# A change to a kernel

A Trainium2 kernel in raw Bass. Each change is traced through the code before it is run; then its result is given, and at the end why.

## The inputs

From the reference program:

~~~python
D_MODEL = 1024
BATCH = 1
SEQ = 512
DEPTH = 2
DEC_BATCH = 8
DEC_SEQ = 4
PAST_LEN = 1024
PAGE_SIZE = 128
N_MIXERS = 2
N_SSM_LAYERS = (DEPTH + 1) // 2
N_ATTN_LAYERS = DEPTH // 2
SSM_GROUP = 16
SSM_GROUPS = D_MODEL // SSM_GROUP
SSM_STATE = 64
SWA_GROUPS = ((128, 1), (512, 4), (2048, 16))
N_SWA_GROUPS = len(SWA_GROUPS)
SWA_HEADS = 8
SWA_HEAD_DIM = 64
SWA_WIDTH = SWA_HEADS * SWA_HEAD_DIM
Q_BLOCK = 128
N_MEM = 256
MEM_HEADS = 4
MEM_HEAD_DIM = D_MODEL // MEM_HEADS
D_FF = -(-8 * D_MODEL // (3 * 256)) * 256
RMS_EPS = 1e-6
LOG_STEP_MIN = math.log(1e-3)
LOG_STEP_MAX = math.log(1e-1)
kernel_name = 'hybrid_s5_dilated_swa_memxattn_step'
~~~

The reference program's inputs, by name, type and shape:

~~~text
x_prompt: float32 [1, 512, 1024]
x_sample: float32 [8, 4, 1024]
mem_prompt: float32 [1, 256, 1024]
state_ssm_re: float32 [1, 8, 64, 64]
state_ssm_im: float32 [1, 8, 64, 64]
cache_swa0_k: float32 [1, 8, 128, 8, 64]
cache_swa0_v: float32 [1, 8, 128, 8, 64]
cache_swa1_k: float32 [1, 8, 512, 8, 64]
cache_swa1_v: float32 [1, 8, 512, 8, 64]
cache_swa2_k: float32 [1, 8, 1024, 8, 64]
cache_swa2_v: float32 [1, 8, 1024, 8, 64]
cache_mem_k: float32 [2, 8, 256, 4, 256]
cache_mem_v: float32 [2, 8, 256, 4, 256]
norm_mix_g: float32 [2, 1024]
norm_mem_g: float32 [2, 1024]
norm_memin_g: float32 [2, 1024]
norm_ffn_g: float32 [2, 1024]
ssm_lambda_re: float32 [1, 64, 64]
ssm_lambda_im: float32 [1, 64, 64]
ssm_b_re: float32 [1, 64, 64, 16]
ssm_b_im: float32 [1, 64, 64, 16]
ssm_c_re: float32 [1, 64, 16, 64]
ssm_c_im: float32 [1, 64, 16, 64]
ssm_d: float32 [1, 1024]
ssm_log_step: float32 [1, 64]
ssm_w_glu: float32 [1, 1024, 1024]
ssm_b_glu: float32 [1, 1024]
attn_w_qkv: float32 [1, 1024, 4608]
attn_q_norm_g: float32 [1, 3, 64]
attn_k_norm_g: float32 [1, 3, 64]
attn_w_o: float32 [1, 512, 1024]
mem_w_q: float32 [2, 1024, 1024]
mem_w_kv: float32 [2, 1024, 2048]
mem_q_norm_g: float32 [2, 256]
mem_k_norm_g: float32 [2, 256]
mem_w_o: float32 [2, 1024, 1024]
ffn_w_in: float32 [2, 1024, 5632]
ffn_w_out: float32 [2, 2816, 1024]
~~~

## The kernel

This version passes the check below. Parts that the changes do not touch are left out, as marked.

~~~python
from contextlib import ExitStack
import numpy as np
import concourse.bass as bass
from concourse import mybir
F32 = mybir.dt.float32
F32R = mybir.dt.float32r
I32 = mybir.dt.int32
ALU = mybir.AluOpType
ACT = mybir.ActivationFunctionType
AX = mybir.AxisListType.X
P = 128
D = 1024
KT = D // P
SEQ, DB, DS = 512, 8, 4
NS = DB * DS
T = SEQ + NS
HT = T // 2
NM, MH, MD = 256, 4, 256
G, GC, GS = 64, 16, 64
CH = 8
NC = SEQ // CH
NCC = NC + DB
GP = G // 2
NB, BG = 4, 8
# ... lines 25 to 29 left out
EPS = 1e-6
BIG = -1e30
UW = 11 * RUNIT
def hybrid_step(nc, a, o):
    with ExitStack() as ctx:
        names = {}
        def S(name):
            if name not in names:
                names[name] = ctx.enter_context(nc.semaphore(name))
            return names[name]
# ... lines 40 to 42 left out
            def did(self, ins, sem=None):
                sem = sem or self.own
                ins.then_inc(S(sem), 1)
                self.n[sem] = self.n.get(sem, 0) + 1
                self.last = (sem, self.n[sem])
            def settle(self):
                if self.last:
                    self.e.wait_ge(S(self.last[0]), self.last[1])
            def need(self, sem, value):
                self.e.wait_ge(S(sem), value)
# ... lines 53 to 60 left out
        ones = sb("ones", P)
        epst = sb("epst", 1)
# ... lines 63 to 66 left out
        mKT0 = sb("mKT", 2 * KT * NM)
        mV0 = sb("mV", 2 * 2 * D)
        mKT = mKT0[:].rearrange("p (l f m) -> p l f m", l=2, f=KT)
        mV = mV0[:].rearrange("p (l c n) -> p l c n", l=2, c=2)
        rstd = sb("rstd", T)
        AR = 26944
        arena = sb("arena", AR)
# ... lines 74 to 76 left out
            def take(self, n, pat=None, **kw):
                v = self.b[:, self.at:self.at + n]
                self.at += n
                assert self.at <= self.size, (self.at, self.size)
                return v.rearrange(pat, **kw) if pat else v
        items, units = {}, {}
        held, uses, turn_of, newest = set(), [0] * 8, [0], [0]
        def item(*key):
            while turn_of[0] % 8 in held:
                turn_of[0] += 1
            bank = turn_of[0] % 8
            turn_of[0] += 1
            items[key] = newest[0] = bank + 8 * uses[bank]
            uses[bank] += 1
# ... lines 91 to 123 left out
        def filled(key, ins):
            ins.then_inc(S(f"bank_full{items[key] % 8}"), 1)
        def full(L, key):
            n = items[key]
            L.e.wait_ge(S(f"bank_full{n % 8}"), n // 8 + 1)
            return ps[:, n % 8, :]
        def free(L, key, ins):
            n = items[key]
            ins.then_inc(S(f"bank_free{n % 8}"), 1)
            L.last = (f"bank_free{n % 8}", n // 8 + 1)
        def landed(e, key):
            n = items[key]
            e.wait_ge(S(f"bank_free{n % 8}"), n // 8 + 1)
# ... lines 137 to 142 left out
        for i in range(2):
            item("par", i)
        for f in range(KT):
# ... lines 146 to 154 stand in the diff
            ends()
            if 1 <= j <= 4:
                item("mkT", l, j - 1)
        def plan_memkv(l, last=8):
            for f in range(KT // 2):
# ... lines 160 to 171 stand in the diff
            if k in (0, 1):
                plan_kv(0, 6 + k, 0)
            if k + 1 < NB:
                plan_four("U", k + 1)
                plan_four("Q", k + 1)
            plan_four("Y", k, (0, 1))
            if k + 1 < NB:
                plan_four("W", k + 1)
            plan_four("Y", k, (2, 3))
            if k + 1 < NB:
                plan_four("K", k + 1)
# ... lines 183 to 337 left out
        A = Space(arena, AR)
        x8 = A.take(CH * 256, "p (s n) -> p s n", s=CH)
        ub = A.take(CH * 256, "p (g s c) -> p g s c", g=16, s=CH)
        Ub = A.take(16 * NCC, "p (g n) -> p g n", g=16)
        CAr = A.take(BG * 9 * GC, "p (g t c) -> p g t c", g=BG, t=9)
        CAi = A.take(BG * 9 * GC, "p (g t c) -> p g t c", g=BG, t=9)
        QBr = A.take(BG * CH * GC, "p (g s c) -> p g s c", g=BG, s=CH)
# ... lines 345 to 351 stand in the diff
        Rr = A.take(GP * NC, "p (g n) -> p g n", g=GP)
        Ri = A.take(GP * NC, "p (g n) -> p g n", g=GP)
        Sr = A.take(BG * (NC + 1), "p (g n) -> p g n", g=BG)
        Si = A.take(BG * (NC + 1), "p (g n) -> p g n", g=BG)
        Bb = A.take(2 * GP * GC, "p (i g c) -> p i g c", i=2, g=GP)
        Ct = A.take(2 * GP * GC, "p (i g c) -> p i g c", i=2, g=GP)
        h0 = A.take(2 * GP * DB, "p (i g b) -> p i g b", i=2, g=GP)
        ws = A.take(2 * GP * DB, "p (i g b) -> p i g b", i=2, g=GP)
        tA = A.take(1024)
        tB = A.take(1024)
        apw = A.take(2 * 9 * GP, "p (i t g) -> p i t g", i=2, t=9)
        arev = A.take(2 * 8 * GP, "p (i t g) -> p i t g", i=2, t=8)
# ... lines 364 to 370 stand in the diff
        CA = [(CAr, CAi), (A.take(BG * 9 * GC, "p (g t c) -> p g t c", g=BG, t=9),
                           ring[:, KT * RUNIT + CH * 256:KT * RUNIT + CH * 256 + BG * 9 * GC]
                           .rearrange("p (g t c) -> p g t c", g=BG, t=9))]
        yb = ring[:, KT * RUNIT:KT * RUNIT + CH * 256].rearrange("p (s n) -> p s n", s=CH)
        CA1_END = KT * RUNIT + CH * 256 + BG * 9 * GC
        D0 = rstd[:, 0:BG * NC].rearrange("p (g n) -> p g n", g=BG)
        craw = E0.take(2 * 4 * P, "p (i t n) -> p i t n", i=2, t=4)
        braw = E0.take(2 * GP * GC, "p (i g c) -> p i g c", i=2, g=GP)
# ... lines 379 to 381 left out
        lstep = E0.take(2)
        drow = E0.take(2 * GC)
        grep = E0.take(CH * GC, "p (s c) -> p s c", s=CH)
# ... lines 385 to 390 stand in the diff
        mkg, kk, pt = mk[:, 0:2 * MD], mk[:, 2 * MD:2 * MD + 1024], mk[:, 2 * MD + 1024:]
        Uq = [[Ub[:, 4 * i:4 * i + 4, :] for i in range(4)],
              [x.rearrange("p (g n) -> p g n", g=4) for x in
               [kk[:, 4 * NCC * i:4 * NCC * i + 4 * NCC] for i in range(3)] + [ring[:, CA1_END:CA1_END + 4 * NCC]]]]
# ... lines 395 to 423 left out
        def sp_params(sp):
# ... lines 425 to 431 left out
                sp.dma_start(prow[79:82, i * SD:(i + 1) * SD], a["attn_k_norm_g"][0]).then_inc(q, 16)
            sp.dma_start(lrow[0:GP, 0, :], a["ssm_lambda_re"][0].rearrange("(g r) p -> g (r p)", r=2)).then_inc(q, 16)
            sp.dma_start(lrow[0:GP, 1, :], a["ssm_lambda_im"][0].rearrange("(g r) p -> g (r p)", r=2)).then_inc(q, 16)
# ... lines 435 to 440 stand in the diff
                for t in range(2):
                    sp.dma_start(hraw[:, 2 * i + t, :], v[P * t:P * t + P]).then_inc(q, 16)
            for i, name in enumerate(("ssm_c_re", "ssm_c_im")):
# ... lines 444 to 453 left out
        def act_loads(sc):
            sc.dma_start(mnat, a["mem_prompt"][0].rearrange("(c p) n -> p c n", p=P)).then_inc(S("ld_mem"), 16)
            sc.dma_start(xnat, a["x_prompt"][0].rearrange("(t p) n -> p t n", p=P)).then_inc(S("ld_x"), 16)
            sc.dma_start(xsn[0:NS], a["x_sample"].rearrange("b t n -> (b t) n")).then_inc(S("ld_x"), 16)
# ... lines 458 to 477 stand in the diff
                landed(sp, ("K", k, 2 * hf + 1))
                if hf == 0 and k > 0:
                    landed(sp, ("Y", k - 1, 3))
                for s in range(CH):
                    c = (CH - 1 - s) * GC
                    sp.dma_start(Tt[GC * s:GC * s + GC, 8 * hf:8 * hf + 8, :],
                                 Kp[hf][:, :, c:c + P]).then_inc(S(f"toep{hf}"), 16)
        def pool_consts(L):
# ... lines 486 to 491 left out
            L.did(nc.gpsimd.memset(ones[:], 1.0))
            L.settle()
# ... lines 494 to 499 stand in the diff
            L.did(nc.gpsimd.memset(Si[:, :, 0:1], 0.0), "consts_ready")
        def vec(L):
            v = nc.vector
            def tt(out, x, y, op, sem=None, dep=True):
                if dep:
                    L.settle()
                L.did(v.tensor_tensor(out, x, y, op), sem)
            def ts(out, x, s1, s2, op0, op1=None, sem=None, dep=True):
                if dep:
                    L.settle()
                if op1 is None:
                    L.did(v.tensor_scalar(out, x, s1, None, op0), sem)
                else:
                    L.did(v.tensor_scalar(out, x, s1, s2, op0, op1), sem)
# ... lines 514 to 521 left out
            def recip(out, x, sem=None):
                L.settle()
                L.did(v.reciprocal(out, x), sem)
# ... lines 525 to 535 left out
        def v_exp(L, out, x, n, r, ii):
            L.ts(r, x, 88.0, -87.0, ALU.min, ALU.max)
            L.ts(n, r, 1.0 / float(np.log(2.0)), MAGIC, ALU.mult, ALU.add)
            L.ts(n, n, -MAGIC, None, ALU.add)
            L.stt(r, n, -LN2H, r, ALU.mult, ALU.add)
            L.stt(r, n, -LN2L, r, ALU.mult, ALU.add)
            f = [1.0]
            for k in range(1, 9):
                f.append(f[-1] / k)
            L.ts(out, r, f[8], f[7], ALU.mult, ALU.add)
            for k in range(6, -1, -1):
                L.tt(out, out, r, ALU.mult)
                L.ts(out, out, f[k], None, ALU.add)
            L.ts(ii, n, 127.0, float(2 ** 23), ALU.add, ALU.mult)
            L.tt(out, out, ii.bitcast(F32), ALU.mult)
# ... lines 551 to 576 left out
        def v_params_early(L):
            L.need("ld_par", 16 * N_PAR)
            L.cp(lrow[0:GP, 2, :].rearrange("g (r p) -> g r p", r=2),
                 lstep[0:GP, :].unsqueeze(2).to_broadcast([GP, 2, GS]), dep=False)
            L.cp(grep[0:G], drow[0:G, GC:].unsqueeze(1).to_broadcast([G, CH, GC]), "par_rows", dep=False)
        def v_params_turned(L):
            b = full(L, ("par", 0))
            free(L, ("par", 0), nc.vector.tensor_copy(gcol[:, 0:82], b[:, 0:82]))
            b = full(L, ("par", 1))
            lr, li, st = [prm[:, i] for i in range(3)]
            L.cp(lr, b[:, 0:GP], dep=False)
            L.cp(li, b[:, GP:2 * GP], dep=False)
            L.cp(st, b[:, 2 * GP:3 * GP], dep=False)
            L.cp(gainU, b[:, 96:160], dep=False)
            free(L, ("par", 1), nc.vector.tensor_copy(Dd[0:GC], b[0:GC, 160:224]))
        def v_states_turned(L):
            b = full(L, ("par", 2))
            for i in range(2):
                L.did(nc.vector.tensor_copy(h0[:, i].rearrange("p g b -> p b g"),
                                            b[:, 256 * i:256 * i + 256].rearrange("p (b g) -> p b g", b=DB)))
            free(L, ("par", 2), nc.vector.memset(tA[:, 0:1], 0.0))
# ... lines 598 to 606 stand in the diff
            v_sincos(L, sn, cs, th, t1, t2, t3)
        def v_powers(L):
            mg, sn, cs = [prm[:, i] for i in (4, 5, 6)]
# ... lines 610 to 612 left out
            L.tt(apw[:, 0, 1], mg, cs, ALU.mult)
            L.tt(apw[:, 1, 1], mg, sn, ALU.mult)
            for k in (1, 2, 4):
                w = tA[:, 0:k * GP].rearrange("p (t g) -> p t g", t=k)
                w2 = tB[:, 0:k * GP].rearrange("p (t g) -> p t g", t=k)
                L.cmul(apw[:, 0, k + 1:2 * k + 1], apw[:, 1, k + 1:2 * k + 1],
                       apw[:, 0, 1:k + 1], apw[:, 1, 1:k + 1],
                       apw[:, 0, k].unsqueeze(1).to_broadcast([P, k, GP]),
                       apw[:, 1, k].unsqueeze(1).to_broadcast([P, k, GP]), w, w2)
# ... lines 622 to 624 left out
        def v_bbar(L):
            lr, li = prm[:, 0], prm[:, 1]
            t1, t2, t3, fr, fi = [prm[:, i] for i in range(7, 12)]
# ... lines 628 to 648 left out
        def v_decay(L):
            mg, sn, cs, t1, t2, t3 = [prm[:, i] for i in range(4, 10)]
            for _ in range(3):
                L.tt(mg, mg, mg, ALU.mult)
            def square():
                L.tt(t1, cs, cs, ALU.mult)
                L.tt(t2, sn, sn, ALU.mult)
                L.tt(t3, cs, sn, ALU.mult)
                L.tt(cs, t1, t2, ALU.subtract)
                L.ts(sn, t3, 2.0, None, ALU.mult)
            for _ in range(3):
                square()
        def v_rotations(L, j0, j1):
            cs, sn, t1, t2, t3 = [prm[:, i] for i in (6, 5, 7, 8, 9)]
            def square():
                L.tt(t1, cs, cs, ALU.mult)
                L.tt(t2, sn, sn, ALU.mult)
                L.tt(t3, cs, sn, ALU.mult)
                L.tt(cs, t1, t2, ALU.subtract)
                L.ts(sn, t3, 2.0, None, ALU.mult)
            if j0 == 0:
                L.settle()
                L.did(nc.vector.memset(Rr[:, :, 0:1], 1.0))
                L.did(nc.vector.memset(Ri[:, :, 0:1], 0.0))
            for j in range(j0, j1):
                k = 1 << j
                w = tA[:, 0:k * GP].rearrange("p (g n) -> p g n", g=GP)
# ... lines 676 to 684 stand in the diff
            else:
                landed(L.e, ("Q", k - 1, 3))
# ... lines 687 to 693 stand in the diff
                R = [arev[:, i, :, G4].rearrange("p t g -> p g t").unsqueeze(3).to_broadcast([P, 4, CH, GC])
                     for i in range(2)]
                L.settle()
                L.did(g.tensor_tensor(QBr[:, g4], R[0], B[0], ALU.mult))
                L.settle()
                L.did(g.tensor_tensor(t, R[1], B[1], ALU.mult))
                L.settle()
                L.did(g.tensor_tensor(QBr[:, g4], QBr[:, g4], t, ALU.subtract))
                L.settle()
                L.did(g.tensor_tensor(QBi[:, g4], R[0], B[1], ALU.mult))
                L.settle()
                L.did(g.tensor_tensor(t, R[1], B[0], ALU.mult))
                L.settle()
                L.did(g.tensor_tensor(QBi[:, g4], QBi[:, g4], t, ALU.add), "qb_ready" if q else None)
        def v_ca(L, k):
# ... lines 709 to 715 left out
            for t0, t1 in ((0, 5), (5, 9)):
                n = t1 - t0
                w = tA[:, 0:BG * n * GC].rearrange("p (g t c) -> p g t c", g=BG, t=n)
                c0, c1, a0, a1 = [x[:, :, t0:t1] for x in (C[0], C[1], R[0], R[1])]
                o0, o1 = CAr[:, :, t0:t1], CAi[:, :, t0:t1]
                L.tt(o0, c0, a0, ALU.mult, dep=(t0 == 0))
                L.tt(w, c1, a1, ALU.mult)
                L.tt(o0, o0, w, ALU.subtract)
                L.tt(o1, c0, a1, ALU.mult, dep=False)
                L.tt(w, c1, a0, ALU.mult)
                L.settle()
                L.did(nc.vector.scalar_tensor_tensor(out=o1.rearrange("p g t c -> p g (t c)"),
                                                     in0=o1.rearrange("p g t c -> p g (t c)"), scalar=-1.0,
# ... lines 729 to 749 stand in the diff
        def v_turned(L, k):
            if k == 1:
                L.need("mk_out", 16 * 4)
            for i in range(4):
                b = full(L, ("U", k, i))
                g0 = 16 * k + 4 * i
                free(L, ("U", k, i), nc.vector.tensor_tensor(
                    Uq[k % 2][i], b[:, 0:4 * NCC].rearrange("p (g n) -> p g n", g=4),
                    gainU[:, g0:g0 + 4].unsqueeze(2).to_broadcast([P, 4, NCC]), ALU.mult))
            for i in (0, 2):
                b = full(L, ("Q", k, i))
                free(L, ("Q", k, i), nc.vector.tensor_copy(
                    Qt[:, i // 2, 4 * (i % 2):4 * (i % 2) + 4].rearrange("p g n -> p (g n)"), b[:, :]))
        def v_states(L, k):
# ... lines 764 to 769 stand in the diff
            def taps(h):
                if k > 0:
                    L.need(f"toep{h}", 16 * CH * k)
# ... lines 773 to 780 left out
            L.cp(D0, prm[:, 4, gs].unsqueeze(2).to_broadcast([P, BG, NC]))
            L.settle()
            L.did(nc.vector.memset(D0[:, :, 0:1], 0.0))
            W = [full(L, ("W", k, i))[:, 0:4 * NCC].rearrange("p (g n) -> p g n", g=4) for i in range(4)]
# ... lines 785 to 794 left out
                free(L, ("W", k, 2 * q), nc.vector.tensor_copy(ws[:, 0, G4], wr[:, :, NC:]))
                free(L, ("W", k, 2 * q + 1), nc.vector.tensor_copy(ws[:, 1, G4], wi[:, :, NC:]))
# ... lines 797 to 836 left out
        def a_yT(L, k):
            s = nc.scalar
            for f in range(2):
                for q in range(2):
# ... lines 841 to 843 left out
                    ins = s.activation(hT[:, ft, 0:SEQ].rearrange("p (c s) -> p s c", s=CH)[:, 4 * q:4 * q + 4],
                                       v4[:, :, 0:NC], ACT.Copy)
                    if q == 0:
                        free(L, ("yT", k, f, q), ins)
                    else:
                        L.did(ins)
                        free(L, ("yT", k, f, q), s.activation(
                            hT[:, ft, SEQ:].rearrange("p (b s) -> p s b", s=DS), v4[:, :, NC:], ACT.Copy))
        def a_stats_mem(L):
            s = nc.scalar
            L.need("ld_mem", 16)
            for c in range(8):
                L.settle()
                L.did(s.activation(scr[:], mnat[:, c // 4, 256 * (c % 4):256 * (c % 4) + 256], ACT.Square,
                                   accum_out=mss[:, c:c + 1]))
            L.settle()
# ... lines 860 to 883 stand in the diff
            L.settle()
            L.did(nc.gpsimd.tensor_tensor(skip, ident[0:GC, 0:GC].unsqueeze(1).to_broadcast([GC, 16, GC]),
                                          Dd[0:GC, 16 * k:16 * k + 16].unsqueeze(2).to_broadcast([GC, 16, GC]),
                                          ALU.mult), "skip_ready")
        def pe_setup(pe):
# ... lines 889 to 892 left out
            b = fill(pe, ("par", 0))
            filled(("par", 0), t.transpose(b[:, 0:82], prow[0:82, :], ident[0:82, 0:82]))
            b = fill(pe, ("par", 1))
            for i in range(3):
                t.transpose(b[:, GP * i:GP * i + GP], lrow[0:GP, i, :], ident[0:GP, 0:GP])
            t.transpose(b[:, 96:160], grep[0:G].rearrange("p s c -> p (s c)"), ident[0:G, 0:G])
            filled(("par", 1), t.transpose(b[0:GC, 160:224], drow[0:G, 0:GC], ident[0:G, 0:G]))
            pe.wait_ge(S("ld_x"), 32)
            for f in range(KT):
                b = fill(pe, ("xT", f))
                for q in range(4):
                    ins = t.transpose(b[:, P * q:P * q + P], xnat[:, q, P * f:P * f + P], ident[:])
                filled(("xT", f), ins)
            for f2 in range(2):
                b = fill(pe, ("xsT", f2))
                for f in range(4):
# ... lines 909 to 914 stand in the diff
                ins = t.transpose(b[:, P * i:P * i + P], hraw[:, i, :], ident[:])
            filled(("par", 2), ins)
            for i in range(2):
                b = fill(pe, ("cT", i))
                for q in range(4):
# ... lines 920 to 928 stand in the diff
                                                         b[:, 0:4 * NS].rearrange("p (f n) -> p f n", f=4), ACT.Copy))
        def pe_uq(pe, k):
            t = nc.tensor
            pe.wait_ge(S("x8_used"), k + 1)
            for i in range(4):
                b = fill(pe, ("U", k, i))
                for g in range(4):
                    ins = t.transpose(b[:, NCC * g:NCC * g + NCC],
                                      ub[0:NCC, 4 * i + g].rearrange("p s c -> p (s c)"), ident[0:NCC, 0:NCC])
                filled(("U", k, i), ins)
            pe.wait_ge(S("qb_ready"), k + 1)
            for i in range(4):
                b = fill(pe, ("Q", k, i))
# ... lines 942 to 975 left out
        def pe_y(pe, k, i2):
# ... lines 977 to 981 left out
            pe.wait_ge(S(f"toep{i2}"), 16 * CH * (k + 1))
# ... lines 983 to 1055 left out
        kraw = kk[:, 0:512].rearrange("p (c n) -> p c n", c=2)
        kout = kk[:, 512:1024].rearrange("p (c n) -> p c n", c=2)
        st = sb("st", 64)
        def mT(l):
            return (memT, memT1)[l]
        def v_mem_norm(L):
            L.need("mss_ready", 1)
            L.did(nc.vector.tensor_reduce(mss[:, 8:10], mss[:, 0:8].rearrange("p (c k) -> p c k", c=2), AX, ALU.add))
            L.ts(mss[:, 8:10], mss[:, 8:10], 1.0 / D, EPS, ALU.mult, ALU.add, sem="mss_ms")
            L.need("mss_sqrt", 1)
            L.recip(mss[:, 8:10], mss[:, 8:10])
            L.settle()
            for c in range(2):
                L.did(nc.vector.tensor_scalar(mnat[:, c], mnat[:, c], mss[:, 8 + c:9 + c], None, ALU.mult),
                      "mnat_ready" if c else None)
        def pe_memkv(pe, l, last=8):
            t = nc.tensor
            pe.wait_ge(S("mnat_ready"), 1)
            for f2 in range(KT // 2):
                b = fill(pe, ("memT", l, f2))
                for q in range(4):
                    f, c = 2 * f2 + q // 2, q % 2
                    ins = t.transpose(b[:, P * q:P * q + P], mnat[:, c, P * f:P * f + P], ident[:])
                filled(("memT", l, f2), ins)
            for f2 in range(KT // 2):
                landed(pe, ("memT", l, f2))
            for j in range(last):
                pe_kv(pe, l, j)
        def pe_kv(pe, l, j):
            t = nc.tensor
            b = fill(pe, ("kv", l, j))
            uready(pe, ("kv", l, j))
            w = uslot(("kv", l, j), KT)
            for c in range(2):
                for k in range(KT):
                    ins = t.matmul(b[:, 256 * c:256 * c + 256], mT(l)[:, k, P * c:P * c + P], w[:, k, :],
                                   start=(k == 0), stop=(k == KT - 1))
            filled(("kv", l, j), ins)
            if 1 <= j <= 4:
                pe.wait_ge(S("mk_ready"), 4 * l + j)
                b = fill(pe, ("mkT", l, j - 1))
                for q in range(4):
                    ins = t.transpose(b[:, P * q:P * q + P], kout[:, q % 2, P * (q // 2):P * (q // 2) + P], ident[:])
                filled(("mkT", l, j - 1), ins)
        def a_value(L, l, jj):
            b = full(L, ("kv", l, 4 + jj))
            free(L, ("kv", l, 4 + jj), nc.scalar.activation(
                mV[:, l, :, 256 * jj:256 * jj + 256], b[:, :].rearrange("p (c n) -> p c n", c=2), ACT.Copy))
        def a_memkv(L, l, last=8):
            s = nc.scalar
            if l == 0:
                landed(L.e, ("par", 0))
            for f2 in range(KT // 2):
                b = full(L, ("memT", l, f2))
                L.did(s.activation(mT(l)[:, 2 * f2], b[:, 0:256], ACT.Copy, scale=g_memin(l, 2 * f2)))
                free(L, ("memT", l, f2), s.activation(mT(l)[:, 2 * f2 + 1], b[:, 256:512], ACT.Copy,
                                                      scale=g_memin(l, 2 * f2 + 1)))
            for j in range(last):
                if l == 1 and j == 4:
                    a_tiles(L, "glu", 0, lambda m: g_mem(0, m))
                if j < 4:
                    b = full(L, ("kv", l, j))
                    if 4 * l + j > 0:
                        L.need("mk_ready", 4 * l + j)
                    free(L, ("kv", l, j), s.activation(kraw.rearrange("p c n -> p (c n)"), b[:, :], ACT.Copy))
                    L.settle()
                    for c in range(2):
                        L.settle()
# ... lines 1124 to 1143 stand in the diff
                                                 in1=mkg[:, MD * l:MD * l + MD], op0=ALU.mult, op1=ALU.mult),
# ... lines 1145 to 1152 stand in the diff
                    load_unit(sp, w, (name, j, s), kt, slice(P * kt * s, P * kt * (s + 1)), cols(j))
        def pe_resid(pe, name, kt, src):
            for j in range(4):
# ... lines 1156 to 1165 left out
        def v_resid(L, name, k, after=None, gain=None, late=0):
# ... lines 1167 to 1204 left out
        def a_tiles(L, name, k, gain, before=None, late=0):
# ... lines 1206 to 1357 left out
        def a_split(L, l, key, i=0, reuse=True):
# ... lines 1359 to 1369 left out
            nc.scalar.activation(w_part(q, 0, key), w_raw(l, key), ACT.Copy).then_inc(S(f"w_hi{q % 2}"), 1)
        def v_split(L, l, key, i=0):
# ... lines 1372 to 1552 left out
        def a_wsplit(L, l, n):
# ... lines 1554 to 1561 left out
            nc.scalar.activation(mw_part(l, n, 0), mw_raw(l, n), ACT.Copy).then_inc(S(f"mw_hi{q % 2}"), 1)
# ... lines 1563 to 1804 left out
        def v_memattn(L, l):
# ... lines 1806 to 1848 left out
            def largest(h, q):
# ... lines 1850 to 1852 left out
                L.ts(ms[:, h % 2, 2 * q:2 * q + 2], ms[:, h % 2, 12 + 2 * q:14 + 2 * q], -SC, None, ALU.mult, sem="nmx_ready")
# ... lines 1854 to 1868 left out
            for h in range(MH):
                largest(h, 0)
                if h == MH - 1:
                    L.need("sexp", l + 1)
                    L.recip(st[:, 11:12], st[:, 9:10])
                    L.ts(psm, psm, st[:, 11:12], None, ALU.mult, sem="sp_ready")
# ... lines 1875 to 1885 left out
                    free(L, ("sp", l), v.tensor_copy(own(pz), b[:, 0:256].rearrange("p (r b t) -> p r b t", b=DB, t=DS)))
# ... lines 1887 to 1891 left out
                if h == MH - 2:
# ... lines 1893 to 1895 left out
                    L.ts(st[:, 8:9], st[:, 10:11], -SC, None, ALU.mult, sem="snmx_ready")
# ... lines 1897 to 2034 left out
        def a_ssplit(L, u):
# ... lines 2036 to 2038 left out
            nc.scalar.activation(s_part(u, 0), s_raw(u), ACT.Copy).then_inc(S("s_hi"), 1)
# ... lines 2040 to 2177 left out
        rx = st[:, 16:21]
# ... lines 2179 to 2193 left out
        def v_qkv(L):
# ... lines 2195 to 2205 left out
            for n in range(26):
# ... lines 2207 to 2212 left out
                if n == 3:
                    L.need("rx_root", 1)
                    L.recip(rx[:, 0:4], rx[:, 0:4])
                    L.recip(rx[0:NS, 4:5], rx[0:NS, 4:5], sem="rx_ready")
# ... lines 2217 to 2317 left out
        def v_attn(L):
            v = nc.vector
            for n in range(NA + 2):
                m = n - 2
                if 1 <= n <= NA:
                    x = 16 * ((n - 1) % 3)
                    L.need("aexp", 2 * n)
                    L.recip(sa[:, x + 10:x + 12], sa[:, x + 8:x + 10], sem="a_inverse")
                    i = 2 * ((n - 1) % 3)
                    L.ts(sc2[:, i], sc2[:, i], sa[:, x + 10:x + 11], None, ALU.mult, sem="ap_first")
# ... lines 2328 to 2330 left out
                if n < NA:
# ... lines 2332 to 2338 left out
                    for e in range(2):
# ... lines 2340 to 2348 left out
                        L.ts(sa[:, x + 6 + e:x + 7 + e], sa[:, x + 4 + e:x + 5 + e], -SS, None, ALU.mult, sem="anmx_ready")
# ... lines 2350 to 2352 left out
        def a_attn(L):
            s = nc.scalar
            for n in range(NA + 2):
# ... lines 2356 to 2365 left out
                if n < NA:
                    x = 16 * (n % 3)
                    for e in range(2):
                        i = 2 * (n % 3) + e
                        L.need("anmx_ready", 2 * n + e + 1)
                        L.did(s.activation(sc2[:, i], sc2[:, i], ACT.Exp, bias=sa[:, x + 6 + e:x + 7 + e], scale=SS,
                                           accum_out=sa[:, x + 8 + e:x + 9 + e]), "aexp")
# ... lines 2373 to 2503 left out
        def v_sattn(L):
# ... lines 2505 to 2515 left out
            def masked(s):
# ... lines 2517 to 2525 left out
                L.ts(sa[:, 42 + s:43 + s], sa[:, 40 + s:41 + s], -SS, None, ALU.mult, sem="bnmx_ready")
            def scaled(s):
                L.need("bexp", s + 1)
                L.recip(sa[:, 46 + s:47 + s], sa[:, 44 + s:45 + s])
                L.ts(sx[:, s], sx[:, s], sa[:, 46 + s:47 + s], None, ALU.mult, sem="bp_ready")
# ... lines 2531 to 2567 left out
        def a_sattn(L):
# ... lines 2569 to 2573 left out
            def weights(s):
                L.need("bnmx_ready", s + 1)
                L.did(s_.activation(sx[:, s], sx[:, s], ACT.Exp, bias=sa[:, 42 + s:43 + s], scale=SS,
                                    accum_out=sa[:, 44 + s:45 + s]), "bexp")
# ... lines 2578 to 2626 left out
        def a_ahead(L, l):
            def step(m):
                if m in (2, 4):
                    a_wsplit(L, l, MH + 1 + m // 2)
                elif m == 6:
                    a_split(L, l, (0,), reuse=False)
            return step
        def v_ahead(L, l):
            def step(m):
                if m in (1, 3):
                    v_wsplit(L, l, MH + 2 + m // 2)
                elif m == 5:
                    v_split(L, l, (0,))
            return step
# ... lines 2641 to 2654 stand in the diff
                    sp.dma_start(o[10][0, 0].rearrange("(c p) h n -> p c h n", p=P)[:, :, j - 2], kout) \
# ... lines 2656 to 2662 stand in the diff
                    load_unit(sp, a["ssm_w_glu"][0], ("glu", 0, 0), KT, slice(0, D), cols(0))
                sp_toeplitz(sp, k)
            for i in range(2):
                landed(sp, ("yT", NB - 1, 1, i))
            load_unit(sp, a["ssm_w_glu"][0], ("glu", 1, 0), KT, slice(0, D), cols(1))
            sp_final(sp)
            for j in (2, 3):
                load_unit(sp, a["ssm_w_glu"][0], ("glu", j, 0), KT, slice(0, D), cols(j))
            for j in range(8):
                load_unit(sp, a["mem_w_kv"][1], ("kv", 1, j), KT, slice(0, D), cols(j))
                if 2 <= j < 6:
                    sp.wait_ge(S("mk_ready"), 4 + j - 1)
                    sp.dma_start(o[10][1, 0].rearrange("(c p) h n -> p c h n", p=P)[:, :, j - 2], kout) \
                      .then_inc(S("mk_out"), 16)
            for l in range(2):
# ... lines 2678 to 2680 left out
                for h in range(MH):
                    load_unit(sp, a["mem_w_q"][l], ("mq", l, h), KT, slice(0, D), cols(h))
# ... lines 2683 to 2687 left out
            sp.wait_ge(S("out"), 16 * n_out[0])
            sp.wait_ge(S("mk_out"), 16 * 8)
        @block.gpsimd
# ... lines 2691 to 2697 stand in the diff
                for j in range(4, 8):
                    landed(pool, ("kv", l, j))
                pool.dma_start(o[11][l, 0].rearrange("(c p) h n -> p c (h n)", p=P), mV[:, l]).then_inc(S("mv_out"), 16)
# ... lines 2701 to 2709 left out
        def _(sc):
            L = Lane(sc, "act_done")
            act_loads(sc)
# ... lines 2713 to 2722 stand in the diff
            for k in range(NB):
                if k in (0, 1):
                    a_value(L, 0, 2 + k)
                if k + 1 < NB:
                    a_q(L, k + 1)
                a_gelu(L, k)
                if k + 1 < NB:
                    a_taps(L, k + 1)
                a_yT(L, k)
                if k + 2 < NB:
                    a_norm8(L, k + 2)
                elif k + 2 == NB:
# ... lines 2735 to 2752 left out
            a_ffn(L, 1)
            a_out(L)
        @block.vector
# ... lines 2756 to 2772 stand in the diff
                v_states(L, k)
            v_gsplit(L, 0)
            v_final(L)
            v_glu(L)
            v_memkv(L, 1)
# ... lines 2778 to 2796 left out
            v_ffn(L, 1)
            v_out(L)
        @block.tensor
# ... lines 2800 to 2807 stand in the diff
            for k in range(NB):
                if k in (0, 1):
                    pe_kv(pe, 0, 6 + k)
                if k + 1 < NB:
                    pe_uq(pe, k + 1)
                pe_y(pe, k, 0)
                if k + 1 < NB:
                    pe_w(pe, k + 1)
                pe_y(pe, k, 1)
                if k + 1 < NB:
# ... lines 2818 to 2850 left out
~~~

## The check

Each version is built for the chip and then run in the instruction-level simulator with its race detector on. The run must end, and the outputs must be finite and agree with the reference within bounds. A version can fail by a data race, a semaphore race, a deadlock, NaN or inf, wrong values, a read of memory that it has not written, or a refusal by the build. The simulator fills memory that was never written with NaN and refuses most reads of bytes that still belong to an earlier tile.

## Change 1, to the kernel above

~~~diff
--- before.py
+++ after.py
@@ -146,9 +146,6 @@
             item("xT", f)
         for f in range(2):
             item("xsT", f)
-        item("par", 2)
-        for i in range(2):
-            item("cT", i)
         def plan_kv(l, j, slot=None):
             item("kv", l, j)
             unit("kv", l, j, slot=slot)
@@ -160,12 +157,19 @@
                 item("memT", l, f)
             for j in range(last):
                 plan_kv(l, j)
-        plan_memkv(0, 5)
         def plan_four(name, k, r=range(4)):
             for i in r:
                 item(name, k, i)
-        for name in "UQW":
-            plan_four(name, 0)
+        plan_memkv(0, 1)
+        item("par", 2)
+        for i in range(2):
+            item("cT", i)
+        for j in range(1, 4):
+            plan_kv(0, j)
+        plan_four("U", 0)
+        plan_four("Q", 0)
+        plan_kv(0, 4)
+        plan_four("W", 0)
         plan_kv(0, 5, 0)
         plan_four("K", 0)
         for k in range(NB):
@@ -345,7 +349,8 @@
         QBi = A.take(BG * CH * GC, "p (g s c) -> p g s c", g=BG, s=CH)
         Qt = A.take(2 * BG * P, "p (i g n) -> p i g n", i=2, g=BG)
         early = A.at
-        Tt = A.take(16 * P, "p (g n) -> p g n", g=16)
+        Tt_flat = A.take(16 * P)
+        Tt = Tt_flat.rearrange("p (g n) -> p g n", g=16)
         Kp = [mKT0[32 * h:32 * h + GC, KT * NM:KT * NM + 8 * 15 * GC].rearrange("p (g n) -> p g n", g=8)
               for h in range(2)]
         E0 = Space(arena, AR, early)
@@ -364,7 +369,7 @@
         prm = A.take(12 * GP, "p (i g) -> p i g", i=12)
         gainU = A.take(G)
         Dd = A.take(G)
-        ss8 = A.take(NB * CH, "p (k s) -> p k s", k=NB)
+        rx = A.take(5)
         r8 = A.take(CH)
         mss = A.take(16)
         fst = A.take(2 * GP, "p (i g) -> p i g", i=2)
@@ -385,6 +390,7 @@
         hflat = hT.rearrange("p k t -> p (k t)")
         xnat = hflat[:, 0:4 * D].rearrange("p (t n) -> p t n", t=4)
         xsn = arena[:, CH * 256:CH * 256 + D]
+        xjunk = arena[:, CH * 256 + D:CH * 256 + 2 * D]
         memT = hflat[:, 4 * T:4 * T + KT * NM].rearrange("p (f m) -> p f m", f=KT)
         mnat = mV0[:, 2 * D:].rearrange("p (c n) -> p c n", c=2)
         mk = sb("mk", KT * RUNIT)
@@ -435,6 +441,7 @@
             sp.dma_start(lstep[0:GP, :], a["ssm_log_step"][0].rearrange("(g r) -> g r", r=2)).then_inc(q, 16)
             sp.dma_start(drow[0:G, 0:GC], a["ssm_d"][0].rearrange("(g c) -> g c", c=GC)).then_inc(q, 16)
             sp.dma_start(drow[0:G, GC:], a["norm_mix_g"][0].rearrange("(g c) -> g c", c=GC)).then_inc(q, 16)
+        def sp_states(sp):
             q = S("ld_hc")
             for i, name in enumerate(("state_ssm_re", "state_ssm_im")):
                 v = a[name][0].rearrange("b (g r) p -> (b g) (r p)", r=2)
@@ -458,20 +465,19 @@
             sc.dma_start(mkg, a["mem_k_norm_g"].rearrange("l n -> (l n)").unsqueeze(0).to_broadcast([P, 2 * MD])) \
               .then_inc(S("ld_bc"), 16)
         xv = a["x_prompt"][0].rearrange("(c s) n -> c s n", s=CH)
-        def sp_x8(sp, pas, k):
-            n = pas * NB + k
-            if 1 <= n <= NB:
-                sp.wait_ge(S("x8_sq"), n)
-            if n > NB:
-                sp.wait_ge(S("x8_used"), n - NB)
-            if n == 0:
+        def sp_x8(sp, k):
+            if k > 0:
+                sp.wait_ge(S("x8_used"), k)
+            else:
                 sp.wait_ge(S("x8_zero"), 1)
             sl = slice(256 * k, 256 * k + 256)
             sp.dma_start(x8[0:NC], xv[:, :, sl]).then_inc(S("ld_x8"), 16)
             sp.dma_start(x8[NC:NCC, DS:CH], a["x_sample"][:, :, sl]).then_inc(S("ld_x8"), 16)
-        def x8_ready(e, pas, k):
-            n = pas * NB + k
-            e.wait_ge(S("ld_x8"), 32 * (n + 1))
+        def sp_r8(sp):
+            sp.wait_ge(S("rx_ready"), 1)
+            for t in range(4):
+                sp.dma_start(r8[16 * t:16 * t + 16, :], rx[:, t:t + 1]).then_inc(S("ld_r8"), 16)
+            sp.dma_start(r8[NC:NCC, DS:CH], rx[0:NS, 4:5]).then_inc(S("ld_r8"), 16)
         def sp_toeplitz(sp, k):
             for hf in range(2):
                 landed(sp, ("K", k, 2 * hf))
@@ -494,6 +500,10 @@
             L.did(nc.gpsimd.memset(epst[:], EPS))
             L.settle()
             L.did(nc.gpsimd.memset(x8[64:NCC, 0:DS, :], 0.0), "x8_zero")
+            L.settle()
+            L.did(nc.gpsimd.memset(r8[0:NCC], 1.0))
+            L.settle()
+            L.did(nc.gpsimd.memset(rx[:], 1.0))
             L.settle()
             L.did(nc.gpsimd.memset(Sr[:, :, 0:1], 0.0))
             L.settle()
@@ -598,9 +608,11 @@
             for i in range(2):
                 b = full(L, ("cT", i))
                 free(L, ("cT", i), nc.vector.tensor_copy(Ct[:, i].rearrange("p g c -> p (g c)"), b[:, :]))
+        def v_exp_step(L):
+            st, t1, t2, t3 = [prm[:, i] for i in (2, 7, 8, 9)]
+            v_exp(L, st, st, t1, t2, t3.bitcast(I32))
         def v_params(L):
             lr, li, st, th, mg, sn, cs, t1, t2, t3, fr, fi = [prm[:, i] for i in range(12)]
-            v_exp(L, st, st, t1, t2, t3.bitcast(I32))
             L.tt(th, li, st, ALU.mult)
             L.tt(t3, lr, st, ALU.mult)
             v_exp(L, mg, t3, t1, t2, fr.bitcast(I32))
@@ -676,9 +688,28 @@
                 w2 = tB[:, 0:k * GP].rearrange("p (g n) -> p g n", g=GP)
                 L.cmul(Rr[:, :, k:2 * k], Ri[:, :, k:2 * k], Rr[:, :, 0:k], Ri[:, :, 0:k],
                        cs.unsqueeze(2).to_broadcast([P, GP, k]), sn.unsqueeze(2).to_broadcast([P, GP, k]), w, w2)
-                if j < 5:
+                if j < 4:
                     square()
-        def pool_qb(L, k):
+                elif j == 4:
+                    L.tt(t1, cs, cs, ALU.mult)
+                    L.tt(t2, sn, sn, ALU.mult)
+                    L.tt(t3, cs, sn, ALU.mult)
+                    L.tt(cs, t1, t2, ALU.subtract)
+                    L.ts(sn, t3, 2.0, None, ALU.mult, sem="rot5_ready")
+        def pool_rotations(L):
+            k = 32
+            cs, sn = [prm[:, i].unsqueeze(2).to_broadcast([P, GP, k]) for i in (6, 5)]
+            w = [x.rearrange("p (g n) -> p g n", g=GP) for x in (Tt_flat[:, 0:k * GP], Tt_flat[:, k * GP:2 * k * GP])]
+            g = nc.gpsimd
+            L.need("rot5_ready", 1)
+            a, b = Rr[:, :, 0:k], Ri[:, :, 0:k]
+            for out, x, y, op in ((Rr, cs, sn, ALU.subtract), (Ri, sn, cs, ALU.add)):
+                L.settle()
+                L.did(g.tensor_tensor(w[0], a, x, ALU.mult))
+                L.did(g.tensor_tensor(w[1], b, y, ALU.mult))
+                L.settle()
+                L.did(g.tensor_tensor(out[:, :, k:2 * k], w[0], w[1], op), "rot_ready" if out is Ri else None)
+        def pool_qb(L, k, parts=range(2)):
             gs = slice(BG * k, BG * k + BG)
             if k == 0:
                 L.need("bbar_ready", 1)
@@ -687,7 +718,7 @@
                 L.need("ca_ready", k)
             g = nc.gpsimd
             t = pt.rearrange("p (g s c) -> p g s c", g=4, s=CH)
-            for q in range(2):
+            for q in parts:
                 g4 = slice(4 * q, 4 * q + 4)
                 G4 = slice(BG * k + 4 * q, BG * k + 4 * q + 4)
                 B = [Bb[:, i, G4].unsqueeze(2).to_broadcast([P, 4, CH, GC]) for i in range(2)]
@@ -729,21 +760,19 @@
                                                      in1=w.rearrange("p g t c -> p g (t c)"),
                                                      op0=ALU.mult, op1=ALU.subtract),
                       "ca_ready" if t1 == 9 else None)
-        def v_stats8(L):
-            L.need("ss8_ready", 1)
-            L.settle()
-            L.did(nc.vector.tensor_reduce(r8[0:NCC], ss8[0:NCC].rearrange("p k s -> p s k"), AX, ALU.add))
-            L.ts(r8[0:NCC], r8[0:NCC], 1.0 / D, EPS, ALU.mult, ALU.add, sem="r8_ms")
-        def v_root8(L):
-            L.need("r8_sqrt", 1)
-            L.recip(r8[0:NCC], r8[0:NCC], sem="r8_ready")
+        def v_stats_x(L):
+            L.need("rx_sums", 1)
+            L.ts(rx, rx, 1.0 / D, EPS, ALU.mult, ALU.add, sem="rx_ms")
+        def v_root_x(L):
+            L.need("rx_sqrt", 1)
+            L.recip(rx, rx, sem="rx_ready")
         def a_norm8(L, k):
             if k == 0:
-                L.need("r8_ready", 1)
+                L.need("ld_r8", 16 * 5)
                 landed(L.e, ("xsT", 1))
             else:
                 full(L, ("U", k - 1, 3))
-            x8_ready(L.e, 1, k)
+            L.need("ld_x8", 32 * (k + 1))
             for s in range(CH):
                 L.did(nc.scalar.activation(ub[0:NCC, :, s, :], x8[0:NCC, s, :].rearrange("p (g c) -> p g c", g=16),
                                            ACT.Copy, scale=r8[0:NCC, s:s + 1]), "x8_used" if s == CH - 1 else None)
@@ -764,6 +793,7 @@
             gs = slice(BG * k, BG * k + BG)
             if k == 0:
                 L.need("consts_ready", 1)
+                L.need("rot_ready", 1)
                 L.settle()
                 for h in range(2):
                     L.did(nc.vector.memset(Kp[h][:, :, 0:7 * GC], 0.0))
@@ -860,24 +890,22 @@
             L.did(s.activation(scr[0:1, 0:1], epst[0:1], ACT.Copy), "mss_ready")
             L.need("mss_ms", 1)
             L.did(s.activation(mss[:, 8:10], mss[:, 8:10], ACT.Sqrt), "mss_sqrt")
-        def a_stats8(L, k):
+        def a_stats_x(L, t):
             s = nc.scalar
-            x8_ready(L.e, 0, k)
-            for i in range(CH):
+            r = P if t < 4 else NS
+            L.settle()
+            L.did(s.activation(xjunk[0:r], xnat[:, t] if t < 4 else xsn[0:NS], ACT.Square, accum_out=rx[0:r, t:t + 1]))
+            if t == 4:
                 L.settle()
-                L.did(s.activation(scr[0:NCC, 0:256], x8[0:NCC, i], ACT.Square, accum_out=ss8[0:NCC, k, i:i + 1]),
-                      ("x8_sq" if i == CH - 1 else None))
-            if k == NB - 1:
-                L.settle()
-                L.did(s.activation(scr[0:1, 0:1], epst[0:1], ACT.Copy), "ss8_ready")
-        def a_root8(L):
-            L.need("r8_ms", 1)
-            L.did(nc.scalar.activation(r8[0:NCC], r8[0:NCC], ACT.Sqrt), "r8_sqrt")
+                L.did(s.activation(scr[0:1, 0:1], epst[0:1], ACT.Copy), "rx_sums")
+        def a_root_x(L):
+            L.need("rx_ms", 1)
+            L.did(nc.scalar.activation(rx, rx, ACT.Sqrt), "rx_sqrt")
         scr = sb("scr", 256)
         skip = scr[0:GC].rearrange("p (g c) -> p g c", g=16)
         def pool_skip(L, k):
             if k == 0:
-                L.need("ss8_ready", 1)
+                L.need("mk_sqrt", 4)
                 landed(L.e, ("par", 1))
             else:
                 landed(L.e, ("K", k - 1, 3))
@@ -909,6 +937,8 @@
                     ins = t.transpose(b[:, NS * f:NS * f + NS], xsn[0:NS, P * (4 * f2 + f):P * (4 * f2 + f) + P],
                                       ident[0:NS, 0:NS])
                 filled(("xsT", f2), ins)
+        def pe_states(pe):
+            t = nc.tensor
             pe.wait_ge(S("ld_hc"), 16 * N_HC)
             b = fill(pe, ("par", 2))
             for i in range(4):
@@ -920,9 +950,14 @@
                     ins = t.transpose(b[:, P * q:P * q + P], craw[:, i, q, :], ident[:])
                 filled(("cT", i), ins)
         def a_xT(L):
+            L.need("ld_x", 32)
+            a_stats_x(L, 0)
+            a_stats_x(L, 1)
             for f in range(KT):
                 b = full(L, ("xT", f))
                 free(L, ("xT", f), nc.scalar.activation(xT[:, f, 0:SEQ], b[:, :], ACT.Copy))
+                if f in (3, 4, 5):
+                    a_stats_x(L, f - 1)
             for q in range(2):
                 b = full(L, ("xsT", q))
                 free(L, ("xsT", q), nc.scalar.activation(xT[:, 4 * q:4 * q + 4, SEQ:],
@@ -1124,20 +1159,39 @@
                         L.did(s.activation(scr[:], kraw[:, c], ACT.Square, accum_out=st[:, c:c + 1]))
                     L.settle()
                     L.did(s.activation(st[:, 2:4], st[:, 0:2], ACT.Sqrt, bias=epst[:], scale=1.0 / MD), "mk_sqrt")
-                    if l == 0:
-                        a_stats8(L, j)
+                    if l == 0 and j:
+                        a_key_turned(L, j - 1)
                 else:
                     a_value(L, l, j - 4)
-        def v_memkv(L, l, between=()):
+                if l == 0 and j == 0:
+                    a_norm8(L, 0)
+        def a_key_turned(L, j):
+            b = full(L, ("mkT", 0, j))
+            free(L, ("mkT", 0, j), nc.scalar.activation(mKT[:, 0, 2 * j:2 * j + 2].rearrange("p f m -> p (f m)"), b[:, :],
+                                                        ACT.Copy))
+        def pool_key(L, j):
+            g = nc.gpsimd
+            L.need("mk_sqrt", j + 1)
+            L.settle()
+            L.did(g.tensor_scalar(st[:, 4:6], st[:, 2:4], -1.0, None, ALU.pow))
+            L.settle()
+            L.did(g.tensor_tensor(st[:, 6:8], st[:, 4:6], st[:, 2:4], ALU.mult))
+            L.settle()
+            L.did(g.tensor_scalar(st[:, 6:8], st[:, 6:8], -1.0, 2.0, ALU.mult, ALU.add))
+            L.settle()
+            L.did(g.tensor_tensor(st[:, 4:6], st[:, 4:6], st[:, 6:8], ALU.mult))
+            L.need("mk_out", 16 * j) if j else L.need("ld_bc", 16)
+            for c in range(2):
+                L.settle()
+                L.did(g.tensor_scalar(kout[:, c], kraw[:, c], st[:, 4 + c:5 + c], None, ALU.mult))
+            L.settle()
+            L.did(g.tensor_tensor(kout, kout, mkg[:, 0:MD].unsqueeze(1).to_broadcast([P, 2, MD]), ALU.mult), "mk_ready")
+        def v_memkv(L, l):
             v = nc.vector
             for j in range(4):
                 L.need("mk_sqrt", 4 * l + j + 1)
                 L.did(v.reciprocal(st[:, 4:6], st[:, 2:4]))
-                if j + l > 0:
-                    L.need("mk_out", 16 * (4 * l + j))
-                    n = items[("mkT", l, j - 1) if j else ("mkT", 0, 3)]
-                if l == 0 and j == 0:
-                    L.need("ld_bc", 16)
+                L.need("mk_out", 16 * (4 * l + j))
                 L.settle()
                 for c in range(2):
                     L.did(v.scalar_tensor_tensor(out=kout[:, c], in0=kraw[:, c], scalar=st[:, 4 + c:5 + c],
@@ -1145,8 +1199,6 @@
                           "mk_ready" if c else None)
                 b = full(L, ("mkT", l, j))
                 free(L, ("mkT", l, j), v.tensor_copy(mKT[:, l, 2 * j:2 * j + 2].rearrange("p f m -> p (f m)"), b[:, :]))
-                if j < len(between):
-                    between[j](L)
         def load_resid(sp, w, name, nu, kt):
             for j in range(4):
                 for s in range(nu):
@@ -2641,14 +2693,12 @@
         @block.sync
         def _(sp):
             sp_params(sp)
-            sp_x8(sp, 0, 0)
             load_unit(sp, a["mem_w_kv"][0], ("kv", 0, 0), KT, slice(0, D), cols(0))
+            sp_states(sp)
             load_unit(sp, a["mem_w_kv"][0], ("kv", 0, 1), KT, slice(0, D), cols(1))
+            sp_x8(sp, 0)
+            sp_r8(sp)
             for j in range(2, 6):
-                if j < NB + 1:
-                    sp_x8(sp, 0, j - 1)
-                elif j == NB + 1:
-                    sp_x8(sp, 1, 0)
                 load_unit(sp, a["mem_w_kv"][0], ("kv", 0, j), KT, slice(0, D), cols(j))
                 if j < 6:
                     sp.wait_ge(S("mk_ready"), j - 1)
@@ -2656,7 +2706,7 @@
                       .then_inc(S("mk_out"), 16)
             for k in range(NB):
                 if k + 1 < NB:
-                    sp_x8(sp, 1, k + 1)
+                    sp_x8(sp, k + 1)
                 if k < 2:
                     load_unit(sp, a["mem_w_kv"][0], ("kv", 0, 6 + k), KT, slice(0, D), cols(6 + k))
                 elif k == 2:
@@ -2691,7 +2741,15 @@
         def _(pool):
             L = Lane(pool, "pool_done")
             pool_consts(L)
-            for k in range(NB):
+            pool_key(L, 0)
+            pool_qb(L, 0, (0,))
+            pool_key(L, 1)
+            pool_qb(L, 0, (1,))
+            pool_key(L, 2)
+            pool_rotations(L)
+            pool_key(L, 3)
+            pool_skip(L, 0)
+            for k in range(1, NB):
                 pool_qb(L, k)
                 pool_skip(L, k)
             for l in range(2):
@@ -2713,10 +2771,11 @@
             L.need("consts_ready", 1)
             a_stats_mem(L)
             a_xT(L)
-            a_memkv(L, 0, 5)
-            a_root8(L)
-            a_norm8(L, 0)
+            a_root_x(L)
+            a_memkv(L, 0, 4)
+            a_key_turned(L, 3)
             a_q(L, 0)
+            a_value(L, 0, 0)
             a_value(L, 0, 1)
             a_taps(L, 0)
             a_norm8(L, 1)
@@ -2756,17 +2815,18 @@
         def _(vv):
             L = Lane(vv, "dve_done")
             vec(L)
-            v_mem_norm(L)
             v_params_early(L)
             v_params_turned(L)
+            v_mem_norm(L)
+            v_exp_step(L)
+            v_stats_x(L)
+            v_root_x(L)
             v_params(L)
-            v_states_turned(L)
             v_powers(L)
             v_bbar(L)
-            v_memkv(L, 0, (v_decay, lambda L: v_rotations(L, 0, 4), lambda L: v_rotations(L, 4, 5)))
-            v_stats8(L)
-            v_root8(L)
-            v_rotations(L, 5, 6)
+            v_states_turned(L)
+            v_decay(L)
+            v_rotations(L, 0, 5)
             for k in range(NB):
                 v_turned(L, k)
                 v_ca(L, k)
@@ -2800,8 +2860,12 @@
         def _(pe):
             pe.wait_ge(S("consts_ready"), 1)
             pe_setup(pe)
-            pe_memkv(pe, 0, 5)
+            pe_memkv(pe, 0, 1)
+            pe_states(pe)
+            for j in range(1, 4):
+                pe_kv(pe, 0, j)
             pe_uq(pe, 0)
+            pe_kv(pe, 0, 4)
             pe_w(pe, 0)
             pe_kv(pe, 0, 5)
             pe_k(pe, 0)
~~~

### Trace

**Step 1, the hunks in order.**
- Plan lists: `par 2`, `cT` move after `plan_memkv(0, 1)`; kv 1 to 3, U, Q, kv 4, W, kv 5 follow (PSUM bank turns).
- `Tt_flat` is split from `Tt`; same bytes.
- `ss8` (64 words) goes; `rx = A.take(5)` comes.
- `xjunk` is arena words 3072 to 4096.
- `sp_states` is split from `sp_params`.
- `sp_x8` loses its statistics pass; `sp_r8` is added (`rx_ready`, `ld_r8`).
- `pool_consts` sets `r8` and `rx` to 1.0.
- `v_exp_step` is split off.
- `v_rotations` signals `rot5_ready`; `pool_rotations` does j = 5; `pool_qb` takes parts.
- `v_stats_x`, `v_root_x`, `a_stats_x`, `a_root_x` replace the `8` versions; `v_states` needs `rot_ready`; `pool_skip` needs `mk_sqrt` 4.
- `pe_states` is split off; `a_xT` calls the statistics.
- `a_memkv` calls `a_norm8(L, 0)` and `a_key_turned`; `pool_key` replaces the layer-0 part of `v_memkv`.
- The five engine programs are reordered.

**Step 2, bank order.** Does the plan match PE's fills? Plan: par 0, par 1, xT 0..7, xsT 0..1, memT 0..3, kv 0, par 2, cT 0, cT 1, kv 1, mkT 0, kv 2, mkT 1, kv 3, mkT 2, U, Q, kv 4, mkT 3, W, kv 5. PE runs `pe_setup`, `pe_memkv(pe, 0, 1)`, `pe_states`, kv 1..3 with mkT inside, `pe_uq`, `pe_kv(pe, 0, 4)`, `pe_w`, `pe_kv(pe, 0, 5)`. The sequences agree.

**Step 3, circular waits.** `pe_uq(pe, 0)` wants `qb_ready` 1 and precedes mkT 3. Pool raises it in `pool_qb(L, 0, (1,))`, after keys 0 and 1, which need only `mk_sqrt` 2 and `mk_out` 16. `pool_key(L, 3)` follows `pool_rotations`, which needs `rot5_ready`; Vector reaches that after par 2 and cT, filled before kv 1. SP's `sp_r8` needs `rx_ready`, raised after `a_root_x`, ahead of `a_memkv`. `a_norm8(L, 0)` needs `ld_r8` 80, which is 4 + 1 DMAs of 16. No cycle appears in the printed lines.

**Step 4, scratch reuse.** `xjunk` lies in `ub` (words 2048 to 4096), and ACT next writes `ub` in `a_norm8`, after `ld_r8`, whose chain goes back through `rx_sums`; ordered. `pool_rotations` writes all 2048 words of `Tt_flat`, on top of `E0` rows such as `craw` and `braw`. `rot5_ready` follows `v_bbar` and `v_states_turned`, and the latter waits for the PE transposes of `hraw` and `craw`. That reuse is closed by `L.need("rot5_ready", 1)`.

**Step 5, r8 content.** Row 128t + p is chunk 16t + p // 8, position p % 8, so `r8[16 * t:16 * t + 16, :]` from `rx[:, t:t + 1]` holds 128 values in the right order. The source is [128, 1] and the destination [16, 8]; the Trainium skill does not say whether the builder accepts unequal shapes with equal counts. This stays a small refusal risk.

**Step 6, `kout` in layer 0.** Who holds back its second writer? The readers of key j−1 are the output DMA and PE's `t.transpose(..., kout[:, q % 2, ...])` in `pe_kv`. For j = 1 PE runs kv 1's matmuls, `filled(("kv", l, j), ins)`, then `pe.wait_ge(S("mk_ready"), 1)`, then transposes `kout` of key 0.

ACT, on kv 1 full, waits for `mk_ready` 1, copies `kraw`, takes squares and raises `mk_sqrt` to 2. Only afterwards does it run `a_key_turned(L, 0)`, which waits for mkT 0.

Pool's `pool_key(L, 1)` waits for `mk_sqrt` 2 and `L.need("mk_out", 16 * j)`, that is 16, then writes `kout[:, c]`. Neither wait follows PE's transposes. `mk_sqrt` 2 follows kv 1's matmuls, which precede the transposes on PE. `mk_out` 16 is the DMA's read alone.

Could `pool_qb(L, 0, (0,))` in between order it? It waits for `bbar_ready`, a Vector signal with no tie to mkT 0. Could SP's path do it? The DMA follows `mk_ready` 1 and the load of kv 2. `load_unit`'s body is left out, but any slot release it needs would come from matmuls before mkT 0.

In the old code the next write came from Vector after `b = full(L, ("mkT", l, j))`, which had waited for the transposes. That edge is gone: the full wait has moved to ACT, after `mk_sqrt`.

Middle trip, j = 2: Pool needs `mk_sqrt` 3 and `mk_out` 32. ACT passed mkT 0 before kv 2, so mkT 0 is ordered, but mkT 1 is read after kv 2 and is not.

Last, j = 3: `mk_sqrt` 4, `mk_out` 48 and `rot5_ready`; mkT 2 stays unordered. So `kout` has a write after read with no edge for j = 1, 2 and 3.

**Step 7, `kraw` and `st`.** ACT's overwrite waits for `mk_ready` j, raised after Pool's reads of both. These are ordered.

**Step 8, the name `rx`.** The kernel later has `rx = st[:, 16:21]` at the same indentation as `st = sb("st", 64)`, inside `hybrid_step`. The new functions are called from the engine programs further down, so they see that later binding. Every new use sees the same bytes of `st`, and `memset(rx[:], 1.0)` covers them, so this alone loses nothing.

The semaphore name is also shared: `v_qkv` runs `L.recip(rx[0:NS, 4:5], rx[0:NS, 4:5], sem="rx_ready")`. `v_root_x` now raises `rx_ready` to 1 much earlier. A later consumer held only by a wait for 1 could pass before Vector's second reciprocal. Those consumers are in left-out lines, so this is a probable second race, not a shown one.

**Step 9, Pool operands.** `pool_key`, `pool_rotations` and `pool_qb` touch SBUF only, in keeping with the Trainium skill's PSUM page, which bars GpSimd from PSUM. `mkg` is guarded by `ld_bc` at j = 0. The `ALU.pow` form on Pool is not covered by the Trainium skill; a Newton step follows it.

**Step 10, weighing.** The `kout` race of step 6 rests on printed lines alone and holds on every schedule, since the detector looks for ordering. It is met in layer 0, before the `rx_ready` reuse. A refusal over the DMA shape or `pow` would come sooner but is only possible. The forecast is a data race on `kout` between Pool's write of key 1 and PE's transposes of key 0.

Verdict before the run: it fails with a data race (chance of passing: 5 in 100).

### Result

The version was refused by the build.

~~~text
AssertionError: tensor_scalar on nc.gpsimd: op0=pow and op1=bypass must each be one of bypass, add, subtract, mult, max, min, is_equal, is_gt, is_ge, is_le, is_lt, the Pool engine's TENSOR_SCALAR op set (neuron-cc: NCC_IXCG966 "Instruction engine check failed (Pool)"; a bit-vector op pair is a Vector-engine-only form there, NCC_IBIR766). not_equal and the bit-vector ops run on nc.vector.tensor_scalar; divide, pow, mod and abs_max on neither engine's tensor_scalar
  line 2912, in kernel: hybrid_step(nc, args, outs)
  line 2740, in hybrid_step: @block.gpsimd
  line 2744, in _: pool_key(L, 0)
  line 1176, in pool_key: L.did(g.tensor_scalar(st[:, 4:6], st[:, 2:4], -1.0, None, ALU.pow))
~~~

## Trying a fix

The message names `pool_key(L, 0)`: `g.tensor_scalar(st[:, 4:6], st[:, 2:4], -1.0, None, ALU.pow)`. Pool's `tensor_scalar` has neither pow nor divide, so the added line cannot be built. Step 9 only marked it as a risk. The inverse must come from an engine with a reciprocal, and Pool must wait for it. Vector fits: layer 1 takes the same reciprocal there. Key 2's root must follow `v_bbar`, because `mk_sqrt` 3 needs key 1, which Pool runs behind `pool_qb` part 0. Two slips are mended too. Pool overwrites `kout` without waiting for PE's transposes of the key before (step 6). The new code also shares the name `rx` and the semaphore `rx_ready` with `v_qkv` (step 8), so own names are the cautious choice.

~~~diff
--- before.py
+++ after.py
@@ -370,5 +370,5 @@
         gainU = A.take(G)
         Dd = A.take(G)
-        rx = A.take(5)
+        x_rms = A.take(5)
         r8 = A.take(CH)
         mss = A.take(16)
@@ -475,8 +475,8 @@
             sp.dma_start(x8[NC:NCC, DS:CH], a["x_sample"][:, :, sl]).then_inc(S("ld_x8"), 16)
         def sp_r8(sp):
-            sp.wait_ge(S("rx_ready"), 1)
+            sp.wait_ge(S("r8_ready"), 1)
             for t in range(4):
-                sp.dma_start(r8[16 * t:16 * t + 16, :], rx[:, t:t + 1]).then_inc(S("ld_r8"), 16)
-            sp.dma_start(r8[NC:NCC, DS:CH], rx[0:NS, 4:5]).then_inc(S("ld_r8"), 16)
+                sp.dma_start(r8[16 * t:16 * t + 16, :], x_rms[:, t:t + 1]).then_inc(S("ld_r8"), 16)
+            sp.dma_start(r8[NC:NCC, DS:CH], x_rms[0:NS, 4:5]).then_inc(S("ld_r8"), 16)
         def sp_toeplitz(sp, k):
             for hf in range(2):
@@ -504,5 +504,5 @@
             L.did(nc.gpsimd.memset(r8[0:NCC], 1.0))
             L.settle()
-            L.did(nc.gpsimd.memset(rx[:], 1.0))
+            L.did(nc.gpsimd.memset(x_rms[:], 1.0))
             L.settle()
             L.did(nc.gpsimd.memset(Sr[:, :, 0:1], 0.0))
@@ -762,9 +762,9 @@
                       "ca_ready" if t1 == 9 else None)
         def v_stats_x(L):
-            L.need("rx_sums", 1)
-            L.ts(rx, rx, 1.0 / D, EPS, ALU.mult, ALU.add, sem="rx_ms")
+            L.need("ss8_ready", 1)
+            L.ts(x_rms, x_rms, 1.0 / D, EPS, ALU.mult, ALU.add, sem="r8_ms")
         def v_root_x(L):
-            L.need("rx_sqrt", 1)
-            L.recip(rx, rx, sem="rx_ready")
+            L.need("r8_sqrt", 1)
+            L.recip(x_rms, x_rms, sem="r8_ready")
         def a_norm8(L, k):
             if k == 0:
@@ -895,11 +895,11 @@
             r = P if t < 4 else NS
             L.settle()
-            L.did(s.activation(xjunk[0:r], xnat[:, t] if t < 4 else xsn[0:NS], ACT.Square, accum_out=rx[0:r, t:t + 1]))
+            L.did(s.activation(xjunk[0:r], xnat[:, t] if t < 4 else xsn[0:NS], ACT.Square, accum_out=x_rms[0:r, t:t + 1]))
             if t == 4:
                 L.settle()
-                L.did(s.activation(scr[0:1, 0:1], epst[0:1], ACT.Copy), "rx_sums")
+                L.did(s.activation(scr[0:1, 0:1], epst[0:1], ACT.Copy), "ss8_ready")
         def a_root_x(L):
-            L.need("rx_ms", 1)
-            L.did(nc.scalar.activation(rx, rx, ACT.Sqrt), "rx_sqrt")
+            L.need("r8_ms", 1)
+            L.did(nc.scalar.activation(x_rms, x_rms, ACT.Sqrt), "r8_sqrt")
         scr = sb("scr", 256)
         skip = scr[0:GC].rearrange("p (g c) -> p g c", g=16)
@@ -1170,16 +1170,15 @@
             free(L, ("mkT", 0, j), nc.scalar.activation(mKT[:, 0, 2 * j:2 * j + 2].rearrange("p f m -> p (f m)"), b[:, :],
                                                         ACT.Copy))
+        def v_key_root(L, j):
+            L.need("mk_sqrt", j + 1)
+            L.recip(st[:, 4:6], st[:, 2:4], sem="mk_inv")
         def pool_key(L, j):
             g = nc.gpsimd
-            L.need("mk_sqrt", j + 1)
-            L.settle()
-            L.did(g.tensor_scalar(st[:, 4:6], st[:, 2:4], -1.0, None, ALU.pow))
-            L.settle()
-            L.did(g.tensor_tensor(st[:, 6:8], st[:, 4:6], st[:, 2:4], ALU.mult))
-            L.settle()
-            L.did(g.tensor_scalar(st[:, 6:8], st[:, 6:8], -1.0, 2.0, ALU.mult, ALU.add))
-            L.settle()
-            L.did(g.tensor_tensor(st[:, 4:6], st[:, 4:6], st[:, 6:8], ALU.mult))
-            L.need("mk_out", 16 * j) if j else L.need("ld_bc", 16)
+            L.need("mk_inv", j + 1)
+            if j:
+                L.need("mk_out", 16 * j)
+                full(L, ("mkT", 0, j - 1))
+            else:
+                L.need("ld_bc", 16)
             for c in range(2):
                 L.settle()
@@ -2823,9 +2822,13 @@
             v_root_x(L)
             v_params(L)
+            v_key_root(L, 0)
             v_powers(L)
             v_bbar(L)
+            v_key_root(L, 1)
             v_states_turned(L)
             v_decay(L)
+            v_key_root(L, 2)
             v_rotations(L, 0, 5)
+            v_key_root(L, 3)
             for k in range(NB):
                 v_turned(L, k)
~~~

No pow is left: Vector raises `mk_inv` once per key and Pool waits for it. Keys 0 and 1 need no qb part, and keys 2 and 3 come after `v_bbar`, so no cycle appears. The `full` wait puts PE's transposes before each `kout` write. One semaphore is new; the others reuse names the change had retired. What remains is what the refusal hid: left-out waits that `v_bbar` may have owed to the old order, and the reshaping DMAs into `r8`. Chance of passing: 62 in 100.

The patched version passed the check.

The run confirms that the patched version builds and passes; it was not run on a chip. The patch cures the fault for the check. It gives up the inverse on Pool: Vector waits for each key again. The cause says the inverse "must come from an engine with a reciprocal", but the message bars pow only in `tensor_scalar`. The choice of own names rests on left-out consumers of `rx_ready`.

## Why change 1 failed

The rule comes from the message: Pool's `tensor_scalar` accepts a fixed set of operators, and pow is outside it. The message also bars pow from Vector's `tensor_scalar`, so moving the same line to Vector would not have helped. The `None` in the refused line is the second scalar, and the second operator is simply left out, so the first operator alone is at fault. Before the change these lines were protected because layer 0 took its inverse with Vector's `reciprocal` inside `v_memkv`.

On a chip. The build refuses this version, so no program exists and nothing reaches a chip.

The trace in hindsight. Step 9 went wrong. It named "The `ALU.pow` form on Pool" as an open point, then let it go with "a Newton step follows it". A refinement step bears on accuracy, not on legality. Step 10 then ranked the refusal as only possible, below the race. The printed code offered a warning: the diff took a Vector `reciprocal` and put a new operator on another engine, and no other printed `tensor_scalar` uses pow. That could not prove the refusal without the builder's op set, but it called for more weight, since a build refusal precedes any race.

Step 6's race on `kout` is sound on the printed lines, but the failing version never ran, so no run showed it. In the patched version `full(L, ("mkT", 0, j - 1))` precedes Pool's write.

Step 5's shape worry was unfounded: those DMAs keep their shapes in the patched version, which passed. The patched version's run does not bear on step 8's reuse of `rx_ready`, because the patched version gives the early statistics their own semaphores; step 8's guess rests on left-out consumers.

Two small slips bear on nothing. Step 1 gives `ss8` 64 words, but `NB * CH` is 4 × 8, 32 words. Step 3 says keys 0 and 1 "need only" `mk_sqrt` 2 and `mk_out` 16, though key 0 also waits for `ld_bc` 16.

To carry over. When a change gives an instruction a new ALU operator or moves it to another engine, check that operator against the op set of that exact instruction on that engine before tracing order, because a refusal comes first.
